# A change to a kernel

A Trainium2 kernel in Tile. Each change is traced through the code before it is run; then its result is given, and at the end why.

## The inputs

From the reference program:

~~~python
D_MODEL = 1024
BATCH = 1
SEQ = 512
DEPTH = 2
HEAD_DIM = 64
SWA_Q_HEADS = 8
SWA_KV_HEADS = 2
SWA_G = SWA_Q_HEADS // SWA_KV_HEADS
DSA_Q_HEADS = 8
DSA_KV_HEADS = 1
DSA_G = DSA_Q_HEADS // DSA_KV_HEADS
IDX_HEADS = 8
IDX_DIM = 32
TOPK_MAX = 256
WINDOW = 128
BLOCK = 128
ROPE_THETA = 10000.0
PLE_DIM = 256
MIX_WIDTH = (SWA_Q_HEADS + DSA_Q_HEADS) * HEAD_DIM
D_FF = -(-(8 * D_MODEL) // (3 * 256)) * 256
DN_ALPHA = (2 * DEPTH) ** 0.25
DN_BETA = (8 * DEPTH) ** -0.25
LN_EPS = 1e-5
NEG = -1e30
IN_SIZES = (SWA_Q_HEADS * HEAD_DIM, SWA_KV_HEADS * HEAD_DIM, SWA_KV_HEADS * HEAD_DIM,
            DSA_Q_HEADS * HEAD_DIM, DSA_KV_HEADS * HEAD_DIM, DSA_KV_HEADS * HEAD_DIM,
            IDX_HEADS * IDX_DIM, IDX_DIM, IDX_HEADS)
IN_COLS = sum(IN_SIZES)
kernel_name = "hymba_swa_sink_dsa_deepnorm_ple"
_drawn_inputs = setup_inputs
def setup_inputs(seed: int = 0) -> dict:
    key = jax.random.key(seed)
    ks = jax.random.split(key, 20)
    nrm = lambda k, shape, scale: jax.random.normal(k, shape, jnp.float32) * scale
    L = DEPTH
    offs = jax.random.randint(ks[2], (BATCH, 1), 0, 1024)
    positions = (offs + jnp.arange(SEQ)[None, :]).astype(jnp.int32)
    return {
        "x": nrm(ks[0], (BATCH, SEQ, D_MODEL), 1.0),
        "p": nrm(ks[1], (DEPTH, BATCH, SEQ, PLE_DIM), 1.0),
        "positions": positions,
        "ln_in_g": 1.0 + nrm(ks[3], (D_MODEL,), 0.02),
        "ln_in_b": nrm(ks[4], (D_MODEL,), 0.02),
        "w_in": nrm(ks[5], (L, D_MODEL, IN_COLS), D_MODEL ** -0.5),
        "attn_sinks": nrm(ks[6], (L, SWA_Q_HEADS), 0.5),
        "idx_k_g": 1.0 + nrm(ks[7], (L, IDX_DIM), 0.02),
        "idx_k_b": nrm(ks[8], (L, IDX_DIM), 0.02),
        "w_o": nrm(ks[9], (L, MIX_WIDTH, D_MODEL), DN_BETA * MIX_WIDTH ** -0.5),
        "ln1_g": 1.0 + nrm(ks[10], (L, D_MODEL), 0.02),
        "ln1_b": nrm(ks[11], (L, D_MODEL), 0.02),
        "w_gu": nrm(ks[12], (L, D_MODEL, 2 * D_FF), D_MODEL ** -0.5),
        "w_down": nrm(ks[13], (L, D_FF, D_MODEL), DN_BETA * D_FF ** -0.5),
        "w_pg": nrm(ks[14], (L, D_MODEL, D_MODEL), D_MODEL ** -0.5),
        "w_pp": nrm(ks[15], (L, PLE_DIM, D_MODEL), DN_BETA * PLE_DIM ** -0.5),
        "ln2_g": 1.0 + nrm(ks[16], (L, D_MODEL), 0.02),
        "ln2_b": nrm(ks[17], (L, D_MODEL), 0.02),
    }
def setup_inputs(seed=0):
    import zlib
    import numpy as np
    out = dict(_drawn_inputs(seed))
    spreads = {}
    factors = {'ln_in_g': 2.79, 'attn_sinks': 22.689, 'idx_k_g': 8.0, 'idx_k_b': 8.0, 'ln_in_b': 2.898}
    for name, (base, spread) in spreads.items():
        noise = np.random.default_rng([zlib.crc32(name.encode()), seed]).standard_normal(out[name].shape)
        drawn = base * np.exp(spread * noise) if base else spread * noise
        out[name] = __import__('jax').numpy.asarray(drawn.astype(out[name].dtype))
    for name, factor in factors.items():
        out[name] = (out[name] * factor).astype(out[name].dtype)
    return out
~~~

## The kernel

This version passes the check below.

~~~python
import math
from contextlib import ExitStack
import numpy as np
import concourse.bass as bass
import concourse.tile as tile
from concourse import mybir
from concourse._compat import with_exitstack
F32 = mybir.dt.float32
F32R = mybir.dt.float32r
I32 = mybir.dt.int32
AF = mybir.ActivationFunctionType
OP = mybir.AluOpType
L = 2
S = 512
D = 1024
NT = S // 128
KT = D // 128
HD = 64
NH = 8
IH = 8
ID = 32
TOPK = 128
FF = 2816
PD = 256
EPS = 1e-5
ALPHA = (2 * L) ** 0.25
NEG = -1e30
TAKEN = -3e38
THETA = 10000.0
QA, KA, QB, KB, QI, NIN = 0, 512, 768, 1280, 1408, 1704
NSLOT, NTMP = 28, 12
D_GI, D_K, D_Q, AHEAD = 8.0, 7.0, 7.0, 2
IDX_PACE, NSTART, R_MAIN, R_TOP = 1.2, 2, 0.6, 2e-3
QS = [("a", 0), ("a", 1), ("b", 0), ("b", 1)]
class Order:
    def __init__(self):
        self.now = 0.0
        self.held = []
    def later(self, delay, fn):
        self.held.append((self.now + delay, fn))
    def tick(self, cost):
        self.now += cost
        while self.held and self.held[0][0] <= self.now:
            self.held.pop(0)[1]()
    def flush(self):
        while self.held:
            self.held.pop(0)[1]()
    def run(self, *streams):
        live = [[0.0, n, g, r] for n, (g, r) in enumerate(streams)]
        while live:
            live.sort(key=lambda e: e[:2])
            for e in live:
                try:
                    c = next(e[2])
                except StopIteration:
                    live.remove(e)
                    break
                if c is not None:
                    c, pace = c if isinstance(c, tuple) else (c, c)
                    e[0] += pace / e[3]
                    self.tick(c)
                    break
            else:
                assert self.held, "every stream waits"
                self.held.pop(0)[1]()
@with_exitstack
def hybrid_kernel(ctx: ExitStack, tc: tile.TileContext, x, p, positions, ln_in_g, ln_in_b, w_in,
                  attn_sinks, idx_k_g, idx_k_b, w_o, ln1_g, ln1_b, w_gu, w_down, w_pg, w_pp,
                  ln2_g, ln2_b, inv_freq, out):
    nc = tc.nc
    PE, V, A, G, SP = nc.tensor, nc.vector, nc.scalar, nc.gpsimd, nc.sync
    const = ctx.enter_context(tc.tile_pool(name="const", bufs=1))
    wst = ctx.enter_context(tc.tile_pool(name="wst", bufs=3))
    wsp = ctx.enter_context(tc.tile_pool(name="wsp", bufs=5))
    slots = ctx.enter_context(tc.tile_pool(name="slots", bufs=NSLOT))
    tmp = ctx.enter_context(tc.tile_pool(name="tmp", bufs=NTMP))
    small = ctx.enter_context(tc.tile_pool(name="small", bufs=6))
    psum = ctx.enter_context(tc.tile_pool(name="psum", bufs=1, space=bass.MemoryType.PSUM))
    order = Order()
    def bank(tag, bufs, dt=F32):
        return psum.tile([128, 512], dt, name=tag, tag=tag, bufs=bufs)
    def acc():
        return bank("acc", 4)
    def slot(dt=F32R):
        return slots.tile([128, 512], dt, name="slot", tag="slot")
    def t2k(dt=F32):
        return tmp.tile([128, 512], dt, name="t2k", tag="t2k")
    def sm(n, name):
        return small.tile([128, n], F32, name=name, tag=name)
    def bcast_row(dst, src_ap, off, n):
        SP.dma_start(dst, bass.AP(tensor=src_ap.tensor, offset=src_ap.offset + off, ap=[[0, 128], [1, n]]))
    xt = []
    for t in range(NT):
        a = const.tile([128, D], F32, name=f"x{t}")
        SP.dma_start(a, x[0, t * 128:(t + 1) * 128, :])
        xt.append(a)
    gb = {}
    def load_gb(key, g_ap, b_ap, off):
        g_t = const.tile([128, D], F32, name="lng", tag="lng")
        b_t = const.tile([128, D], F32, name="lnb", tag="lnb")
        bcast_row(g_t, g_ap, off, D)
        bcast_row(b_t, b_ap, off, D)
        gb[key] = (g_t, b_t)
    load_gb("in", ln_in_g, ln_in_b, 0)
    wq = []
    def plan(a, *cols, extra=False):
        wq.append((a, cols, extra))
    def rows(w, k, a, c0, c1):
        return w[k * 128:(k + a) * 128, c0:c1]
    GROUPS = ((0, 6), (6, FF // 256))
    for l in range(L):
        for k in range(0, KT, 2):
            plan(2, rows(w_in[l], k, 2, QI, NIN))
        for k in range(0, KT, 2):
            plan(2, rows(w_in[l], k, 2, KA, KA + 256), rows(w_in[l], k, 2, KB, KB + 128))
        for c in (QA, QA + 256, QB, QB + 256):
            for k in range(0, KT, 4):
                plan(4, rows(w_in[l], k, 4, c, c + 256))
        for k0 in (0, 4):
            for h in range(2):
                for k in range(k0, k0 + 4, 2):
                    plan(2, rows(w_o[l], k, 2, h * 512, (h + 1) * 512))
        for lo, hi in GROUPS:
            for f in range(lo, hi):
                for c in (f * 256, FF + f * 256):
                    for k in range(0, KT, 4):
                        plan(4, rows(w_gu[l], k, 4, c, c + 256))
            for h in range(2):
                for f in range(lo, hi):
                    plan(2, rows(w_down[l], 2 * f, 2, h * 512, (h + 1) * 512))
        for h in range(2):
            for k in range(0, KT, 2):
                plan(2, rows(w_pg[l], k, 2, h * 512, (h + 1) * 512), extra=h == 1)
            plan(2, rows(w_pp[l], 0, 2, h * 512, (h + 1) * 512), extra=h == 1)
    wst_live, w_live = {}, {}
    W_AHEAD, ST_AHEAD = 5, 3
    wpos = dict(dma=0, split=0, use=0, room=W_AHEAD)
    def w_pump():
        while True:
            go = False
            if wpos["dma"] < len(wq) and wpos["dma"] < wpos["split"] + ST_AHEAD:
                a, cols, _ = wq[wpos["dma"]]
                n = sum(ap.shape[1] for ap in cols)
                st = wst.tile([128, 1024], F32, name="wst", tag="wst")
                sv = st[:, :a * n].rearrange("p (a n) -> p a n", a=a)
                o = 0
                for ap in cols:
                    SP.dma_start(sv[:, :, o:o + ap.shape[1]], ap.rearrange("(a p) n -> p a n", p=128))
                    o += ap.shape[1]
                wst_live[wpos["dma"]] = st
                wpos["dma"] += 1
                go = True
            if wpos["split"] < wpos["dma"] and (wpos["room"] or wq[wpos["split"]][2]):
                i = wpos["split"]
                a, cols, extra = wq[i]
                n = sum(ap.shape[1] for ap in cols)
                st = wst_live.pop(i)
                if extra:
                    w = [[slot() for _ in range(a)] for _ in range(2)]
                    for k in range(a):
                        A.copy(w[0][k], st[:, k * n:(k + 1) * n])
                        V.tensor_tensor(w[1][k], st[:, k * n:(k + 1) * n], w[0][k], OP.subtract)
                    w_live[i] = w
                else:
                    wpos["room"] -= 1
                    w = wsp.tile([128, 2, 1024], F32R, name="wsp", tag="wsp")
                    A.copy(w[:, 0, :a * n], st[:, :a * n])
                    G.tensor_tensor(w[:, 1, :a * n], st[:, :a * n], w[:, 0, :a * n], OP.subtract)
                    w = w[:, :, :a * n].rearrange("p s (a n) -> p s a n", a=a)
                    w_live[i] = [[w[:, r, k] for k in range(a)] for r in range(2)]
                wpos["split"] += 1
                go = True
            if not go:
                return
    def w_take():
        i = wpos["use"]
        wpos["use"] += 1
        assert i in w_live, (i, wpos)
        return w_live.pop(i)
    def w_rel():
        wpos["room"] += 1
        w_pump()
    w_pump()
    def mm3(o, sh, sl, mh, ml, start, stop):
        PE.matmul(o, sh, mh, start=start, stop=False)
        PE.matmul(o, sh, ml, start=False, stop=False)
        PE.matmul(o, sl, mh, start=False, stop=stop)
    jp = const.tile([128, 128], I32, name="jp")
    G.iota(jp, pattern=[[1, 128]], base=0, channel_multiplier=-1)
    idf = const.tile([128, 128], F32, name="idf")
    V.tensor_scalar(idf, jp, 0.0, None, op0=OP.is_equal)
    idr = const.tile([128, 128], F32R, name="idr")
    V.tensor_copy(idr, idf)
    causal = const.tile([128, S], F32, name="causal")
    G.memset(causal[:, :S - 128], 0.0)
    V.tensor_scalar(causal[:, S - 128:], jp, 0.0, NEG, op0=OP.is_gt, op1=OP.mult)
    win = const.tile([128, 256], F32, name="win")
    V.tensor_scalar(win[:, :128], jp, 0.0, NEG, op0=OP.is_le, op1=OP.mult)
    V.tensor_copy(win[:, 128:], causal[:, S - 128:])
    sink = const.tile([128, L, NH], F32, name="sink")
    bcast_row(sink.rearrange("p a b -> p (a b)"), attn_sinks, 0, L * NH)
    ikg = const.tile([128, L, ID], F32, name="ikg")
    ikb = const.tile([128, L, ID], F32, name="ikb")
    bcast_row(ikg.rearrange("p a b -> p (a b)"), idx_k_g, 0, L * ID)
    bcast_row(ikb.rearrange("p a b -> p (a b)"), idx_k_b, 0, L * ID)
    def rstd_of(var, n=1):
        v = sm(1, "lnv")
        s = sm(1, "lns")
        t = sm(1, "lnt")
        V.tensor_scalar(v, var, EPS, None, op0=OP.add)
        V.tensor_scalar(t.bitcast(I32), v.bitcast(I32), 1, None, op0=OP.logical_shift_right)
        V.tensor_scalar(s.bitcast(I32), t.bitcast(I32), -1.0, float(0x5F3759DF), op0=OP.mult, op1=OP.add)
        for _ in range(3):
            V.scalar_tensor_tensor(t, s, s, v, op0=OP.mult, op1=OP.mult)
            V.tensor_scalar(t, t, -0.5, 1.5, op0=OP.mult, op1=OP.add)
            V.tensor_tensor(s, s, t, OP.mult)
        return s
    stats = {}
    def ln_stats(t, h):
        if h == 0:
            stats[t] = small.tile([128, 2, 6], F32, name="bst", tag="bst")
        V.bn_stats(stats[t][:, h, :], xt[t][:, h * 512:(h + 1) * 512])
    def ln_apply(t, key):
        g_t, b_t = gb[key]
        mv = sm(2, "bmv")
        V.bn_aggr(mv, stats.pop(t))
        rs = rstd_of(mv[:, 1:2])
        nm = sm(1, "lnm")
        V.scalar_tensor_tensor(nm, mv[:, 0:1], -1.0, rs, op0=OP.mult, op1=OP.mult)
        c = slice(512, D)
        A.activation(xt[t][:, c], xt[t][:, c], AF.Identity, bias=nm, scale=rs)
        c = slice(0, 512)
        V.scalar_tensor_tensor(xt[t][:, c], xt[t][:, c], mv[:, 0:1], g_t[:, c], op0=OP.subtract, op1=OP.mult)
        V.scalar_tensor_tensor(xt[t][:, c], xt[t][:, c], rs, b_t[:, c], op0=OP.mult, op1=OP.add)
        c = slice(512, D)
        V.tensor_tensor(xt[t][:, c], xt[t][:, c], g_t[:, c], OP.mult)
        G.tensor_tensor(xt[t][:, c], xt[t][:, c], b_t[:, c], OP.add)
    fh = const.tile([128, KT, S], F32R, name="fh")
    fl = const.tile([128, KT, S], F32R, name="fl")
    def to_features(t):
        ts = slice(t * 128, (t + 1) * 128)
        for j in range(KT // 4):
            ps = bank("tp", 2)
            for i in range(4):
                k = 4 * j + i
                PE.transpose(ps[:, i * 128:(i + 1) * 128], xt[t][:, k * 128:(k + 1) * 128], idf)
            pv = ps.rearrange("p (a n) -> p a n", a=4)
            A.copy(fh[:, 4 * j:4 * j + 4, ts], pv)
            V.tensor_tensor(fl[:, 4 * j:4 * j + 4, ts], pv, fh[:, 4 * j:4 * j + 4, ts], OP.subtract)
    for t in range(NT):
        for h in range(2):
            ln_stats(t, h)
        ln_apply(t, "in")
    posi = const.tile([128, NT], I32, name="posi")
    SP.dma_start(posi, bass.AP(tensor=positions.tensor, offset=positions.offset, ap=[[1, 128], [128, NT]]))
    invf = const.tile([128, 48], F32, name="invf")
    bcast_row(invf, inv_freq, 0, 48)
    posf = const.tile([128, NT], F32, name="posf")
    V.tensor_copy(posf, posi)
    cos64 = const.tile([128, NT, 64], F32, name="cos64")
    sin64 = const.tile([128, NT, 64], F32, name="sin64")
    cos32 = const.tile([128, NT, 32], F32, name="cos32")
    sin32 = const.tile([128, NT, 32], F32, name="sin32")
    def split_bits(v, bits):
        e = math.floor(math.log2(abs(v)))
        q = 2.0 ** (e - bits + 1)
        return math.floor(v / q) * q
    def rotary():
        n = NT * 48
        ang, kk, aa = t2k(), t2k(), t2k()
        a3 = ang[:, :n].rearrange("p (t f) -> p t f", t=NT)
        V.tensor_tensor(a3, posf[:, :, None].to_broadcast([128, NT, 48]),
                        invf[:, None, :].to_broadcast([128, NT, 48]), OP.mult)
        magic = 1.5 * 2.0 ** 23
        for period, bits, terms in ((2 * math.pi * 4096, 7, 6), (2 * math.pi, 11, 4)):
            V.tensor_scalar(kk[:, :n], ang[:, :n], 1.0 / period, magic, op0=OP.mult, op1=OP.add)
            V.tensor_scalar(kk[:, :n], kk[:, :n], magic, None, op0=OP.subtract)
            rest = period
            for i in range(terms):
                c = split_bits(rest, bits) if i < terms - 1 else float(np.float32(rest))
                rest -= c
                V.scalar_tensor_tensor(ang[:, :n], kk[:, :n], -c, ang[:, :n], op0=OP.mult, op1=OP.add)
        lim = 3.1415925
        V.tensor_scalar(ang[:, :n], ang[:, :n], lim, -lim, op0=OP.min, op1=OP.max)
        V.tensor_scalar(kk[:, :n], ang[:, :n], -1.0, None, op0=OP.mult)
        V.tensor_tensor(kk[:, :n], kk[:, :n], ang[:, :n], OP.max)
        V.tensor_scalar(kk[:, :n], kk[:, :n], -1.0, math.pi / 2, op0=OP.mult, op1=OP.add)
        A.activation(aa[:, :n], ang[:, :n], AF.Sin)
        A.activation(kk[:, :n], kk[:, :n], AF.Sin)
        s3 = aa[:, :n].rearrange("p (t f) -> p t f", t=NT)
        c3 = kk[:, :n].rearrange("p (t f) -> p t f", t=NT)
        for c_t, s_t, f0, h in ((cos64, sin64, 0, 32), (cos32, sin32, 32, 16)):
            V.tensor_copy(c_t[:, :, :h], c3[:, :, f0:f0 + h])
            V.tensor_copy(c_t[:, :, h:], c3[:, :, f0:f0 + h])
            V.tensor_copy(s_t[:, :, h:], s3[:, :, f0:f0 + h])
            V.tensor_scalar(s_t[:, :, :h], s3[:, :, f0:f0 + h], -1.0, None, op0=OP.mult)
    rotary()
    def rope(src, t, n, d, hi, lo, dup):
        h = d // 2
        c_t, s_t = (cos64, sin64) if d == 64 else (cos32, sin32)
        t1 = t2k()[:, :n * d].rearrange("p (n d) -> p n d", n=n)
        t2 = t2k()[:, :n * d].rearrange("p (n d) -> p n d", n=n)
        V.tensor_tensor(t1, src, c_t[:, t, None, :].to_broadcast([128, n, d]), OP.mult)
        V.tensor_tensor(t2[:, :, :h], src[:, :, h:], s_t[:, t, None, :h].to_broadcast([128, n, h]), OP.mult)
        V.tensor_tensor(t2[:, :, h:], src[:, :, :h], s_t[:, t, None, h:].to_broadcast([128, n, h]), OP.mult)
        G.tensor_tensor(t1, t1, t2, OP.add)
        s = t1 if dup == 1 else t1[:, :, None, :].to_broadcast([128, n, dup, d])
        A.copy(hi, s)
        G.tensor_tensor(lo, s, hi, OP.subtract)
    def turn(dst, src, n):
        ps = bank("tp", 2, F32R)
        for i in range(n):
            PE.transpose(ps[:, i * 128:(i + 1) * 128], src[:, i * 128:(i + 1) * 128], idr)
        A.copy(dst, ps[:, :n * 128])
    ALL = ((0, 1), (2, 3))
    TAIL = ((0, 1), (2,), (3,))
    def tok(t):
        return slice(t * 128, (t + 1) * 128)
    def from_f(t, k):
        return fh[:, k, tok(t)], fl[:, k, tok(t)]
    def take(n):
        return [w_take() for _ in range(n)]
    def project(ws, n, blocks, lhs, done, last, nk=KT):
        a = nk // len(ws)
        ps = [acc() for _ in blocks]
        for k in range(nk):
            wh, wl = (ws[k // a][r][k % a] for r in range(2))
            for i, t in enumerate(blocks):
                xh, xl = lhs(t, k)
                mm3(ps[i][:, :n], xh, xl, wh, wl, k == 0, k == nk - 1)
            if last and k % a == a - 1:
                w_rel()
            yield 3 * len(blocks) * 0.218 * n / 512
        for i, t in enumerate(blocks):
            done(t, ps[i])
    for l in range(L):
        kT = {(c, s): slot() for c in range(3) for s in range(2)}
        kiT = slot()
        qiT, qT, work, wi, vt, ma = {}, {}, {}, {}, {}, {}
        ready = set()
        def gi_out(t, ps):
            st, mv = sm(6, "kst6"), sm(2, "kmv")
            V.bn_stats(st, ps[:, 256:288])
            V.bn_aggr(mv, st)
            rs = rstd_of(mv[:, 1:2])
            kn = sm(ID, "kn")
            V.scalar_tensor_tensor(kn, ps[:, 256:288], mv[:, 0:1], ikg[:, l], op0=OP.subtract, op1=OP.mult)
            V.scalar_tensor_tensor(kn, kn, rs, ikb[:, l], op0=OP.mult, op1=OP.add)
            ks = slot()
            iv = ks[:, :128].rearrange("p (s u d) -> p s u d", s=2, u=2)
            rope(kn[:, None, :], t, 1, ID, iv[:, None, 0], iv[:, None, 1], 2)
            qs = []
            if t > 0:
                wi[t] = small.tile([128, IH], F32, name="wi", tag="wi", bufs=4)
                V.tensor_scalar(wi[t], ps[:, 288:296], IH ** -0.5 * ID ** -0.5, None, op0=OP.mult)
                qs = [slot(), slot()]
                r1 = ps[:, :256].rearrange("p (n d) -> p n d", n=IH)
                for j in range(2):
                    qv = qs[j].rearrange("p (n u s d) -> p n u s d", n=4, u=2, s=2)
                    rope(r1[:, 4 * j:4 * j + 4], t, 4, ID, qv[:, :, :, 0], qv[:, :, :, 1], 2)
            def turns():
                turn(kiT[:, tok(t)], ks, 1)
                for j, q in enumerate(qs):
                    qiT[t, j] = slot()
                    turn(qiT[t, j], q, 4)
                ready.add(("i", t))
                order.tick(0.6)
            order.later(D_GI, turns)
        def kv_out(t, ps):
            vt[t] = slot(F32)
            G.memset(vt[t][:, :448], 0.0)
            kss = []
            for c0, n, o in ((0, 2, 0), (2, 1, 256)):
                ks = slot()
                kv = ks[:, :n * 256].rearrange("p (n s u d) -> p n s u d", n=n, s=2, u=2)
                rope(ps[:, o:o + n * 64].rearrange("p (n d) -> p n d", n=n), t, n, HD, kv[:, :, 0], kv[:, :, 1], 2)
                for i in range(n):
                    v = o + (n + i) * 64
                    A.copy(vt[t][:, 64 + 128 * (c0 + i):128 * (c0 + i + 1)], ps[:, v:v + 64])
                kss.append((c0, n, ks))
            def turns():
                for c0, n, ks in kss:
                    pt = bank("tp", 2, F32R)
                    for i in range(2 * n):
                        PE.transpose(pt[:, i * 128:(i + 1) * 128], ks[:, i * 128:(i + 1) * 128], idr)
                    for i in range(2 * n):
                        A.copy(kT[c0 + i // 2, i % 2][:, tok(t)], pt[:, i * 128:(i + 1) * 128])
                ready.add(("k", t))
                order.tick(0.4)
            order.later(D_K, turns)
        def q_out(kind, g):
            def f(t, ps):
                qs = slot()
                qv = qs.rearrange("p (n s d) -> p n s d", n=4, s=2)
                rope(ps[:, :256].rearrange("p (n d) -> p n d", n=4), t, 4, HD, qv[:, :, 0], qv[:, :, 1], 1)
                def turns():
                    qo = slot()
                    turn(qo, qs, 4)
                    qT[kind, t, g] = qo
                    ready.add((kind, t, g))
                    order.tick(0.3)
                order.later(D_Q, turns)
            return f
        def wait(*keys):
            while not all(k in ready for k in keys):
                yield None
        def index():
            for t in range(1, NT):
                yield from wait(*[("i", b) for b in range(t + 1)])
                nk = (t + 1) * 128
                work[t] = const.tile([128, nk], F32, name=f"work{t}", tag=f"work{t}")
                for h in range(IH):
                    ps = bank("sc", 2)
                    PE.matmul(ps[:, :nk], qiT[t, h // 4][:, (h % 4) * 128:(h % 4 + 1) * 128], kiT[:, :nk],
                              start=True, stop=True)
                    r = t2k()
                    A.activation(r[:, :nk], ps[:, :nk], AF.Relu)
                    V.scalar_tensor_tensor(work[t], r[:, :nk], wi[t][:, h:h + 1],
                                           causal[:, S - nk:] if h == 0 else work[t], op0=OP.mult, op1=OP.add)
                    yield 0.22 * nk / 512, IDX_PACE
                ready.add(("w", t))
        def topk():
            for t in range(1, NT):
                yield from wait(("w", t))
                w = work[t]
                for _ in range(TOPK // 8):
                    m8 = sm(8, "m8")
                    V.max(m8, w)
                    V.match_replace(w, m8, w, TAKEN)
                    yield 1e-3
                V.tensor_scalar(w, w, TAKEN / 2, NEG, op0=OP.is_gt, op1=OP.mult)
                ready.add(("s", t))
        def scores(kind, t, g, st):
            if kind == "a":
                k0, nk, c = max(0, t - 1) * 128, (256 if t else 128), g
                mask = win if t else win[:, 128:]
                yield from wait((kind, t, g), *[("k", b) for b in range(max(2, t + 1))])
            else:
                k0, nk, c = 0, (t + 1) * 128, 2
                yield from wait((kind, t, g), *[("k", b) for b in range(max(2, t + 1))], *[("s", t)] * (t > 0))
                mask = work[t] if t else causal[:, S - 128:]
            nn = max(nk, 256)
            per = 512 // nn
            mx, ng, sums = sm(4, "mx"), sm(4, "ng"), sm(4, "sums")
            es = []
            for j in range(4):
                if j % per == 0:
                    ps, e = bank("sc", 2), t2k()
                o = j % per * nn
                for s in range(2):
                    PE.matmul(ps[:, o:o + nn], qT[kind, t, g][:, j * 128:(j + 1) * 128], kT[c, s][:, k0:k0 + nn],
                              start=(s == 0), stop=(s == 1))
                es.append(e[:, o:o + nk])
                V.tensor_tensor_reduce(es[j], ps[:, o:o + nk], mask, HD ** -0.5, -3e38, op0=OP.add, op1=OP.max,
                                       accum_out=mx[:, j:j + 1])
                yield 0.44 * nn / 512
            if kind == "a":
                sk = sink[:, l, 4 * g:4 * g + 4]
                V.tensor_tensor(mx, mx, sk, OP.max)
            V.tensor_scalar(ng, mx, -1.0, None, op0=OP.mult)
            for j in range(4):
                A.activation(es[j], es[j], AF.Exp, bias=ng[:, j:j + 1], scale=1.0, accum_out=sums[:, j:j + 1])
            if kind == "a":
                ek = sm(4, "ek")
                V.tensor_tensor(ek, sk, ng, OP.add)
                A.activation(ek, ek, AF.Exp)
                V.tensor_tensor(sums, sums, ek, OP.add)
            V.reciprocal(sums, sums)
            rb = small.tile([128, 256], F32, name="rb", tag="rb", bufs=3)
            V.tensor_copy(rb.rearrange("p (j d) -> p j d", j=4), sums[:, :, None].to_broadcast([128, 4, 64]))
            st.extend([es, rb, k0 // 128, nk // 128])
        def values(kind, t, g, st):
            es, rb, b0, nb = st
            c = g if kind == "a" else 2
            o = acc()[:, :256].rearrange("p (a n) -> p a n", a=2)
            pts = {}
            if kind == "b":
                yield from wait("x read")
            def pv(b):
                for u in range(2):
                    f = 64 + 128 * c - 64 * u
                    PE.matmul(o, vt[b0 + b][:, f:f + 128], pts[b][:, u], start=b == 0 and u == 0,
                              stop=b == nb - 1 and u == 1)
            for b in range(nb):
                ps = bank("tp", 2)
                for j in range(4):
                    PE.transpose(ps[:, j * 128:(j + 1) * 128], es[j][:, b * 128:(b + 1) * 128], idf)
                pt = t2k()
                A.copy(pt, ps)
                pts[b] = pt.rearrange("p (a u n) -> p u a n", a=2, u=2)
                yield 0.44
                if b:
                    pv(b - 1)
                    yield 0.87
            pr = bank("tp", 2)
            for a in range(2):
                PE.transpose(pr[:, a * 128:(a + 1) * 128], rb[:, a * 128:(a + 1) * 128], idf)
            tt = t2k()
            rr, of = (tt[:, i * 256:(i + 1) * 256].rearrange("p (a n) -> p a n", a=2) for i in range(2))
            A.copy(rr, pr[:, :256].rearrange("p (a n) -> p a n", a=2))
            yield 0.44
            pv(nb - 1)
            yield 0.87
            V.tensor_tensor(of, o, rr, OP.mult)
            if kind == "a":
                m = ma[t, g] = slot().rearrange("p (s a n) -> p s a n", s=2, a=2)
                hi, lo = m[:, 0], m[:, 1]
            else:
                k = 4 + 2 * g
                hi, lo = fh[:, k:k + 2, tok(t)], fl[:, k:k + 2, tok(t)]
            A.copy(hi, of)
            G.tensor_tensor(lo, of, hi, OP.subtract)
            ready.add(("m" + kind, t, g))
        units = [("a", t, g) for g in range(2) for t in range(NT)] + [("b", t, g) for t in range(NT) for g in range(2)]
        def attention():
            st = {}
            for i in range(len(units) + AHEAD):
                gs = []
                if i < len(units):
                    st[i] = []
                    gs.append(scores(*units[i], st[i]))
                if i >= AHEAD:
                    gs.append(values(*units[i - AHEAD], st.pop(i - AHEAD)))
                while gs:
                    none = True
                    for g in list(gs):
                        try:
                            c = next(g)
                        except StopIteration:
                            gs.remove(g)
                            none = False
                            continue
                        if c is not None:
                            none = False
                            yield c
                    if none:
                        yield None
        def res_out(h, scale, norm=None, stat=False):
            c = slice(h * 512, (h + 1) * 512)
            def f(t, ps):
                if scale is None:
                    V.tensor_tensor(xt[t][:, c], ps, xt[t][:, c], OP.add)
                else:
                    V.scalar_tensor_tensor(xt[t][:, c], xt[t][:, c], scale, ps, op0=OP.mult, op1=OP.add)
                if stat:
                    ln_stats(t, h)
                if norm is not None:
                    ln_apply(t, norm)
            return f
        def from_ma(t, k):
            m = ma[t, k // 2]
            return m[:, 0, k % 2], m[:, 1, k % 2]
        def queries(kind, g):
            ws = take(2)
            for b in ALL:
                yield from project(ws, 256, b, from_f, q_out(kind, g), b is ALL[-1])
        def start():
            ws = take(4)
            for t in range(NT):
                if l == 0 or t == 3:
                    to_features(t)
                    yield 0.9
                yield from project(ws, 296, (t,), from_f, gi_out, t == 3)
            ws = take(4)
            for b in ALL:
                yield from project(ws, 384, b, from_f, kv_out, b is ALL[-1])
            for q in QS[:NSTART]:
                yield from queries(*q)
        def rest():
            for q in QS[NSTART:]:
                yield from queries(*q)
            ready.add("x read")
            yield from wait(*[("ma", t, g) for t in range(NT) for g in range(2)])
            for h in range(2):
                ws = take(2)
                for b in ALL:
                    yield from project(ws, 512, b, from_ma, res_out(h, ALPHA), b is ALL[-1], 4)
        order.run((start(), 1.0), (index(), 1.0))
        order.run((rest(), R_MAIN), (attention(), 1.0), (topk(), R_TOP))
        order.flush()
        load_gb(("1", l), ln1_g, ln1_b, l * D)
        wo = [take(2), take(2)]
        def last_o():
            for b in TAIL:
                for h in range(2):
                    yield from project(wo[h], 512, b, lambda t, k: from_f(t, k + 4),
                                       res_out(h, None, ("1", l) if h == 1 else None, True), b is TAIL[-1], 4)
        order.run((last_o(), 1.0))
        load_gb(("2", l), ln2_g, ln2_b, l * D)
        def gate_up(first):
            ps = {}
            ws = take(4)
            if first:
                to_features(0)
                to_features(1)
            for r in ((0, 256), (256, 512)) if first else ((0, 512),):
                for j in range(2):
                    for f in range(2):
                        if (j, f) not in ps:
                            ps[j, f] = acc()
                    for k in range(KT):
                        wh, wl = (ws[2 * j + k // 4][s][k % 4] for s in range(2))
                        for f in range(2):
                            fs = slice(f * 128, (f + 1) * 128)
                            mm3(ps[j, f][:, r[0]:r[1]], wh[:, fs], wl[:, fs],
                                fh[:, k, r[0]:r[1]], fl[:, k, r[0]:r[1]], k == 0, k == KT - 1)
                        if r[1] == 512 and k % 4 == 3:
                            w_rel()
                    if first and r[0] == 0:
                        to_features(2 + j)
            hs = []
            for f in range(2):
                a, b = t2k(), t2k()
                A.activation(a, ps[0, f], AF.Silu)
                V.tensor_tensor(b, ps[1, f], a, OP.mult)
                h = [slot(), slot()]
                A.copy(h[0], b)
                V.tensor_tensor(h[1], b, h[0], OP.subtract)
                hs.append(h)
            return hs
        for gi, (lo, hi) in enumerate(GROUPS):
            hs = []
            for f in range(lo, hi):
                hs += gate_up(f == 0)
                if gi == 1 and f == lo:
                    pT = {}
                    for k in range(2):
                        ps = bank("tp", 2)
                        for t in range(NT):
                            o = t % 2 * 256 + k * 128
                            PE.transpose(ps[:, tok(t)], pin[t // 2][:, o:o + 128], idf)
                        pT[k] = [slot(), slot()]
                        A.copy(pT[k][0], ps)
                        V.tensor_tensor(pT[k][1], ps, pT[k][0], OP.subtract)
            if gi == 0:
                pin = [slot(F32), slot(F32)]
                for i in range(2):
                    SP.dma_start(pin[i].rearrange("p (t n) -> p t n", t=2),
                                 p[l, 0, i * 256:(i + 1) * 256].rearrange("(t p) n -> p t n", p=128))
            for h in range(2):
                ps = [acc() for _ in range(NT)]
                n = len(hs)
                for j in range(n):
                    if j % 2 == 0:
                        w = w_take()
                    for t in range(NT):
                        mm3(ps[t], hs[j][0][:, tok(t)], hs[j][1][:, tok(t)], w[0][j % 2], w[1][j % 2],
                            j == 0, j == n - 1)
                    if j % 2 == 1:
                        w_rel()
                for t in range(NT):
                    res_out(h, ALPHA if gi == 0 else None)(t, ps[t])
        wg = [take(5) if h == 0 else None for h in range(2)]
        for b in TAIL:
            for h in range(2):
                if wg[h] is None:
                    wg[h] = take(5)
                ws = wg[h]
                c = slice(h * 512, (h + 1) * 512)
                ps = [acc() for _ in b]
                pq = [bank("sc", 2) for _ in b]
                for k in range(KT):
                    w = ws[k // 2]
                    for i, t in enumerate(b):
                        mm3(ps[i], *from_f(t, k), w[0][k % 2], w[1][k % 2], k == 0, k == KT - 1)
                    if b is TAIL[-1] and h == 0 and k % 2 == 1:
                        w_rel()
                for k in range(2):
                    w = ws[4]
                    for i, t in enumerate(b):
                        mm3(pq[i], pT[k][0][:, tok(t)], pT[k][1][:, tok(t)], w[0][k], w[1][k], k == 0, k == 1)
                if b is TAIL[-1] and h == 0:
                    w_rel()
                for i, t in enumerate(b):
                    a = t2k()
                    A.activation(a, ps[i], AF.Sigmoid)
                    V.tensor_tensor(a, pq[i], a, OP.mult)
                    V.tensor_tensor(xt[t][:, c], xt[t][:, c], a, OP.add)
                    ln_stats(t, h)
                    if h == 1:
                        ln_apply(t, ("2", l))
                        if l == L - 1:
                            SP.dma_start(out[0, tok(t), :], xt[t])
            if l < L - 1 and b == (2,):
                to_features(0)
                to_features(1)
        if l < L - 1:
            to_features(2)
_INS = ["x", "p", "positions", "ln_in_g", "ln_in_b", "w_in", "attn_sinks", "idx_k_g", "idx_k_b", "w_o",
        "ln1_g", "ln1_b", "w_gu", "w_down", "w_pg", "w_pp", "ln2_g", "ln2_b"]
def kernel(**inputs):
    import concourse.bacc as _bacc
    from concourse.bass_utils import run_bass_kernel_spmd as _run
    nc = _bacc.Bacc("TRN2", target_bir_lowering=False, num_devices=1)
    arrays, args = {}, []
    ins = [(n, np.ascontiguousarray(np.asarray(inputs[n]))) for n in _INS]
    inv = np.concatenate([THETA ** -(np.arange(h, dtype=np.float32) / np.float32(h)).astype(np.float64)
                          for h in (HD // 2, ID // 2)]).astype(np.float32)
    for name, a in ins + [("inv_freq", inv)]:
        arrays[f"in_{name}_dram"] = a
        args.append(nc.dram_tensor(f"in_{name}_dram", a.shape, mybir.dt.from_np(a.dtype), kind="ExternalInput").ap())
    o = nc.dram_tensor("out_0_dram", (1, S, D), F32, kind="ExternalOutput").ap()
    with tile.TileContext(nc) as tc:
        hybrid_kernel(tc, *args, o)
    r = _run(nc, [arrays], core_ids=[0])
    return r.results[0]["out_0_dram"]
~~~

## The check

Each version is built for the chip and then run in the instruction-level simulator with its race detector on. The run must end, and the outputs must be finite and agree with the reference within bounds. A version can fail by a data race, a semaphore race, a deadlock, NaN or inf, wrong values, a read of memory that it has not written, or a refusal by the build. The simulator fills memory that was never written with NaN and refuses most reads of bytes that still belong to an earlier tile. Tile gives a tile its slot at its first write; tiles of one tag take their slots in the order in which the code first writes them, while other ready work may be reordered; a deadlock over slots is found when the kernel is built. The race detector takes semaphore waits and drains, with what follows from them, as order. Queue order serves between TensorE's matmuls and transposes, except in the row-tile case below; on another engine it does not order a compute instruction's write after an earlier compute instruction's read, whatever the distance. It also counts as data races, when nothing orders them, two engines on one PSUM bank and 32-partition quadrant, reads included; two matmuls from different row tiles of one tiling mode into one bank and quadrant; and two Pool instructions in which different Q7 cores both read or both write the same 16 partitions, the cores being counted from each operand's start partition. A wait on an engine's compute instruction covers its earlier compute instructions. Most reads of SBUF or PSUM bytes last written under another tensor's name are refused, padding included.

## Change 1, to the kernel above

~~~diff
--- before.py
+++ after.py
@@ -30,7 +30,7 @@
 QA, KA, QB, KB, QI, NIN = 0, 512, 768, 1280, 1408, 1704
 NSLOT, NTMP = 28, 12
 D_GI, D_K, D_Q, AHEAD = 8.0, 7.0, 7.0, 2
-IDX_PACE, NSTART, R_MAIN, R_TOP = 1.2, 2, 0.6, 2e-3
+IDX_PACE, NSTART, R_MAIN, R_TOP = 1.2, 2, 0.6, 1e-3
 QS = [("a", 0), ("a", 1), ("b", 0), ("b", 1)]
 class Order:
     def __init__(self):
@@ -74,11 +74,11 @@
     wsp = ctx.enter_context(tc.tile_pool(name="wsp", bufs=5))
     slots = ctx.enter_context(tc.tile_pool(name="slots", bufs=NSLOT))
     tmp = ctx.enter_context(tc.tile_pool(name="tmp", bufs=NTMP))
-    small = ctx.enter_context(tc.tile_pool(name="small", bufs=6))
+    small = ctx.enter_context(tc.tile_pool(name="small", bufs=4))
     psum = ctx.enter_context(tc.tile_pool(name="psum", bufs=1, space=bass.MemoryType.PSUM))
     order = Order()
     def bank(tag, bufs, dt=F32):
-        return psum.tile([128, 512], dt, name=tag, tag=tag, bufs=bufs)
+        return psum.tile([128, 512], dt, name="bank", tag="bank", bufs=8)
     def acc():
         return bank("acc", 4)
     def slot(dt=F32R):
@@ -91,9 +91,14 @@
         SP.dma_start(dst, bass.AP(tensor=src_ap.tensor, offset=src_ap.offset + off, ap=[[0, 128], [1, n]]))
     xt = []
     for t in range(NT):
-        a = const.tile([128, D], F32, name=f"x{t}")
-        SP.dma_start(a, x[0, t * 128:(t + 1) * 128, :])
-        xt.append(a)
+        xt.append(const.tile([128, D], F32, name=f"x{t}"))
+    def load_x(t):
+        SP.dma_start(xt[t], x[0, t * 128:(t + 1) * 128, :])
+    load_x(0)
+    posi = const.tile([128, NT], I32, name="posi")
+    SP.dma_start(posi, bass.AP(tensor=positions.tensor, offset=positions.offset, ap=[[1, 128], [128, NT]]))
+    invf = const.tile([128, 48], F32, name="invf")
+    bcast_row(invf, inv_freq, 0, 48)
     gb = {}
     def load_gb(key, g_ap, b_ap, off):
         g_t = const.tile([128, D], F32, name="lng", tag="lng")
@@ -102,6 +107,7 @@
         bcast_row(b_t, b_ap, off, D)
         gb[key] = (g_t, b_t)
     load_gb("in", ln_in_g, ln_in_b, 0)
+    load_x(1)
     wq = []
     def plan(a, *cols, extra=False):
         wq.append((a, cols, extra))
@@ -181,6 +187,8 @@
         wpos["room"] += 1
         w_pump()
     w_pump()
+    load_x(2)
+    load_x(3)
     def mm3(o, sh, sl, mh, ml, start, stop):
         PE.matmul(o, sh, mh, start=start, stop=False)
         PE.matmul(o, sh, ml, start=False, stop=False)
@@ -204,14 +212,18 @@
     bcast_row(ikg.rearrange("p a b -> p (a b)"), idx_k_g, 0, L * ID)
     bcast_row(ikb.rearrange("p a b -> p (a b)"), idx_k_b, 0, L * ID)
     def rstd_of(var, n=1):
-        v = sm(1, "lnv")
-        s = sm(1, "lns")
-        t = sm(1, "lnt")
+        v = sm(n, f"lnv{n}")
+        s = sm(n, f"lns{n}")
+        t = sm(n, f"lnt{n}")
         V.tensor_scalar(v, var, EPS, None, op0=OP.add)
         V.tensor_scalar(t.bitcast(I32), v.bitcast(I32), 1, None, op0=OP.logical_shift_right)
         V.tensor_scalar(s.bitcast(I32), t.bitcast(I32), -1.0, float(0x5F3759DF), op0=OP.mult, op1=OP.add)
         for _ in range(3):
-            V.scalar_tensor_tensor(t, s, s, v, op0=OP.mult, op1=OP.mult)
+            if n == 1:
+                V.scalar_tensor_tensor(t, s, s, v, op0=OP.mult, op1=OP.mult)
+            else:
+                V.tensor_tensor(t, s, s, OP.mult)
+                V.tensor_tensor(t, t, v, OP.mult)
             V.tensor_scalar(t, t, -0.5, 1.5, op0=OP.mult, op1=OP.add)
             V.tensor_tensor(s, s, t, OP.mult)
         return s
@@ -220,7 +232,7 @@
         if h == 0:
             stats[t] = small.tile([128, 2, 6], F32, name="bst", tag="bst")
         V.bn_stats(stats[t][:, h, :], xt[t][:, h * 512:(h + 1) * 512])
-    def ln_apply(t, key):
+    def ln_apply(t, key, last=False):
         g_t, b_t = gb[key]
         mv = sm(2, "bmv")
         V.bn_aggr(mv, stats.pop(t))
@@ -232,9 +244,13 @@
         c = slice(0, 512)
         V.scalar_tensor_tensor(xt[t][:, c], xt[t][:, c], mv[:, 0:1], g_t[:, c], op0=OP.subtract, op1=OP.mult)
         V.scalar_tensor_tensor(xt[t][:, c], xt[t][:, c], rs, b_t[:, c], op0=OP.mult, op1=OP.add)
+        if last:
+            SP.dma_start(out[0, t * 128:(t + 1) * 128, c], xt[t][:, c])
         c = slice(512, D)
         V.tensor_tensor(xt[t][:, c], xt[t][:, c], g_t[:, c], OP.mult)
-        G.tensor_tensor(xt[t][:, c], xt[t][:, c], b_t[:, c], OP.add)
+        (V if last else G).tensor_tensor(xt[t][:, c], xt[t][:, c], b_t[:, c], OP.add)
+        if last:
+            SP.dma_start(out[0, t * 128:(t + 1) * 128, c], xt[t][:, c])
     fh = const.tile([128, KT, S], F32R, name="fh")
     fl = const.tile([128, KT, S], F32R, name="fl")
     def to_features(t):
@@ -247,14 +263,12 @@
             pv = ps.rearrange("p (a n) -> p a n", a=4)
             A.copy(fh[:, 4 * j:4 * j + 4, ts], pv)
             V.tensor_tensor(fl[:, 4 * j:4 * j + 4, ts], pv, fh[:, 4 * j:4 * j + 4, ts], OP.subtract)
-    for t in range(NT):
+    def ln_in(t):
         for h in range(2):
             ln_stats(t, h)
         ln_apply(t, "in")
-    posi = const.tile([128, NT], I32, name="posi")
-    SP.dma_start(posi, bass.AP(tensor=positions.tensor, offset=positions.offset, ap=[[1, 128], [128, NT]]))
-    invf = const.tile([128, 48], F32, name="invf")
-    bcast_row(invf, inv_freq, 0, 48)
+    ln_in(0)
+    ln_in(1)
     posf = const.tile([128, NT], F32, name="posf")
     V.tensor_copy(posf, posi)
     cos64 = const.tile([128, NT, 64], F32, name="cos64")
@@ -295,15 +309,21 @@
             V.tensor_copy(s_t[:, :, h:], s3[:, :, f0:f0 + h])
             V.tensor_scalar(s_t[:, :, :h], s3[:, :, f0:f0 + h], -1.0, None, op0=OP.mult)
     rotary()
-    def rope(src, t, n, d, hi, lo, dup):
+    ln_in(2)
+    ln_in(3)
+    def rope(src, t, n, d, hi, lo, dup, each=False):
         h = d // 2
         c_t, s_t = (cos64, sin64) if d == 64 else (cos32, sin32)
+        if each:
+            c_t, s_t = c_t[:, t:t + n], s_t[:, t:t + n]
+        else:
+            c_t, s_t = (q[:, t, None, :].to_broadcast([128, n, d]) for q in (c_t, s_t))
         t1 = t2k()[:, :n * d].rearrange("p (n d) -> p n d", n=n)
         t2 = t2k()[:, :n * d].rearrange("p (n d) -> p n d", n=n)
-        V.tensor_tensor(t1, src, c_t[:, t, None, :].to_broadcast([128, n, d]), OP.mult)
-        V.tensor_tensor(t2[:, :, :h], src[:, :, h:], s_t[:, t, None, :h].to_broadcast([128, n, h]), OP.mult)
-        V.tensor_tensor(t2[:, :, h:], src[:, :, :h], s_t[:, t, None, h:].to_broadcast([128, n, h]), OP.mult)
-        G.tensor_tensor(t1, t1, t2, OP.add)
+        V.tensor_tensor(t1, src, c_t, OP.mult)
+        V.tensor_tensor(t2[:, :, :h], src[:, :, h:], s_t[:, :, :h], OP.mult)
+        V.tensor_tensor(t2[:, :, h:], src[:, :, :h], s_t[:, :, h:], OP.mult)
+        V.tensor_tensor(t1, t1, t2, OP.add)
         s = t1 if dup == 1 else t1[:, :, None, :].to_broadcast([128, n, dup, d])
         A.copy(hi, s)
         G.tensor_tensor(lo, s, hi, OP.subtract)
@@ -338,17 +358,16 @@
         kiT = slot()
         qiT, qT, work, wi, vt, ma = {}, {}, {}, {}, {}, {}
         ready = set()
+        kin, kmv = {}, {}
         def gi_out(t, ps):
-            st, mv = sm(6, "kst6"), sm(2, "kmv")
+            u = t % 2
+            if u == 0:
+                kin[t] = sm(2 * ID, "kin").rearrange("p (u d) -> p u d", u=2)
+                kmv[t] = sm(4, "kmv").rearrange("p (u d) -> p u d", u=2)
+            st = sm(6, "kst6")
+            A.copy(kin[t - u][:, u], ps[:, 256:288])
             V.bn_stats(st, ps[:, 256:288])
-            V.bn_aggr(mv, st)
-            rs = rstd_of(mv[:, 1:2])
-            kn = sm(ID, "kn")
-            V.scalar_tensor_tensor(kn, ps[:, 256:288], mv[:, 0:1], ikg[:, l], op0=OP.subtract, op1=OP.mult)
-            V.scalar_tensor_tensor(kn, kn, rs, ikb[:, l], op0=OP.mult, op1=OP.add)
-            ks = slot()
-            iv = ks[:, :128].rearrange("p (s u d) -> p s u d", s=2, u=2)
-            rope(kn[:, None, :], t, 1, ID, iv[:, None, 0], iv[:, None, 1], 2)
+            V.bn_aggr(kmv[t - u][:, u], st)
             qs = []
             if t > 0:
                 wi[t] = small.tile([128, IH], F32, name="wi", tag="wi", bufs=4)
@@ -358,8 +377,20 @@
                 for j in range(2):
                     qv = qs[j].rearrange("p (n u s d) -> p n u s d", n=4, u=2, s=2)
                     rope(r1[:, 4 * j:4 * j + 4], t, 4, ID, qv[:, :, :, 0], qv[:, :, :, 1], 2)
+            if u == 1:
+                t0 = t - 1
+                kn, mv = kin[t0], kmv[t0]
+                rs = rstd_of(mv[:, :, 1], 2)
+                for i in range(2):
+                    V.scalar_tensor_tensor(kn[:, i], kn[:, i], mv[:, i, 0:1], ikg[:, l], op0=OP.subtract, op1=OP.mult)
+                    V.scalar_tensor_tensor(kn[:, i], kn[:, i], rs[:, i:i + 1], ikb[:, l], op0=OP.mult, op1=OP.add)
+                ks = slot()
+                iv = ks[:, :256].rearrange("p (t s u d) -> p t s u d", t=2, s=2, u=2)
+                rope(kn, t0, 2, ID, iv[:, :, 0], iv[:, :, 1], 2, each=True)
             def turns():
-                turn(kiT[:, tok(t)], ks, 1)
+                if u == 1:
+                    turn(kiT[:, t0 * 128:(t + 1) * 128], ks, 2)
+                    ready.add(("ki", t0))
                 for j, q in enumerate(qs):
                     qiT[t, j] = slot()
                     turn(qiT[t, j], q, 4)
@@ -406,7 +437,7 @@
                 yield None
         def index():
             for t in range(1, NT):
-                yield from wait(*[("i", b) for b in range(t + 1)])
+                yield from wait(("i", t), *[("ki", b) for b in range(0, t + 1, 2)])
                 nk = (t + 1) * 128
                 work[t] = const.tile([128, nk], F32, name=f"work{t}", tag=f"work{t}")
                 for h in range(IH):
@@ -678,9 +709,7 @@
                     V.tensor_tensor(xt[t][:, c], xt[t][:, c], a, OP.add)
                     ln_stats(t, h)
                     if h == 1:
-                        ln_apply(t, ("2", l))
-                        if l == L - 1:
-                            SP.dma_start(out[0, tok(t), :], xt[t])
+                        ln_apply(t, ("2", l), l == L - 1)
             if l < L - 1 and b == (2,):
                 to_features(0)
                 to_features(1)
~~~

### Trace

1. The hunks in order:
   - `R_TOP` goes from 2e-3 to 1e-3.
   - Pool `small` goes from 6 to 4 bufs.
   - PSUM tags acc/tp/sc (4+2+2) become one tag `bank` with 8 bufs.
   - The DMAs of x, `posi` and `invf` are reordered.
   - `rstd_of` gets width-n tiles, and n=2 uses two `tensor_tensor`.
   - `ln_apply(last)` stores each half separately and adds the second half on V.
   - The `ln_in` calls are split around `rotary()`.
   - `rope` gets `each`, broadcasts before slicing, and moves one add from G to V.
   - `gi_out` pairs the index keys of two blocks through `kin` and `kmv`, with one `ks` of 256 columns.
   - `index` waits on `("ki", b)`.
   - The final store moves into `ln_apply`.

2. `R_TOP`. A topk yield advances its virtual time by 1e-3/1e-3 = 1.0 instead of 0.5. One t takes 16 yields, so s1, s2 and s3 come at about 16, 32 and 48. An "a" unit costs about 0.88 + 3.06, so eight reach about 31. The b units of t=2 start near 43 and those of t=3 near 55, after their masks. If a mask were late, `scores` yields None and topk still runs, since every `("w", t)` was added in the previous `order.run`. "every stream waits" is not reached.

3. `small` at 4. Is any tag live more than 4 times?
   - `bst`: `last_o` with b=(0,1) holds two between h=0 and h=1; `ln_in` holds one.
   - `mx`, `ng`, `sums`, `ek`: one unit's scores run at a time, and `sums` dies at the copy into `rb`.
   - `rb` keeps bufs=3 and `wi` keeps bufs=4.
   - `kin` and `kmv` have two per layer; `m8` one at a time.
   All fit, and the pool shrinks.

4. One PSUM tag. 8 × 2 KiB is 16 KiB, the whole partition, as 4+2+2 was. Simultaneous holders:
   - `gate_up` holds 4 accumulators plus a transpose bank or two.
   - The final stage holds 2 `ps` + 2 `pq`, plus transposes.
   - Attention holds 1 `o`, up to 2 score banks and up to 2 transpose banks, beside 2 of `project`.
   None exceeds 8.

5. The common tag now forces first writes in code order across the three uses. Can that close a cycle with tag `t2k` (12)? Take scores of b t=3 g=1 beside values of b t=2 g=1. `es` of the units t=2 g=1 and t=3 g=0 holds 4+4, then e1, pt0, e2, pt1 make 12. e3 is the 13th, and pt0 is freed by `pv(0)`, later in the code. `pv(0)` first writes `o`, which in bank order now comes after the score bank of e3. That bank is written by PE and needs only `qT` and `kT`. So the score bank and then `o` get their banks, pt0 is released and e3 is written.

6. The next trip: e4 waits again, with 8 `es`, e1..e3 and pt1 live. The transposes of block b=2 write a bank after the score bank of e4. Held are `o`, that score bank, the transpose bank and at most 2 of `project`, that is 5 of 8. Those transposes are the last readers of the t=2 g=1 `es`, so slots come free. `res_out` uses no `t2k`, so main's banks drain as well. The query projections with `rope` end near virtual time 35, before this stage. No cycle.

7. Can bank contents or accumulate bits go stale under the new reuse? Each group still opens with `start=True`: `k == 0`, `s == 0`, `j == 0`, `b == 0 and u == 0`, and a literal `start=True` in `index`. Two score groups sharing a bank run one after the other, so clearing bits does not hurt the finished one. The Trainium skill's PSUM page says a first matmul clears bits, not data, and here nothing later accumulates on the finished columns. Reads stay inside written columns: `A.copy(pt, ps)` follows 4 transposes, `pr[:, :256]` follows 2, and `ps[:, o:o + nk]` lies within `nn`. Handing a bank on waits for all accessors of the released tile.

8. Moved DMAs. `load_x(0)` and `load_x(1)` precede `ln_in(0)` and `ln_in(1)`, and `load_x(2)`, `load_x(3)` follow `w_pump()` but precede `ln_in(2)`. `posi` and `invf` are written before `V.tensor_copy(posf, posi)` and `rotary()`. The `lng`/`lnb` tiles are replaced only at `load_gb(("1", 0), ...)`, after all four `ln_in`. The x tiles keep distinct names.

9. `rstd_of(mv[:, :, 1], 2)`. `mv` is [128,2,2], so the view is [128,2] with step 2, matching `v`. t = s·s, then t·v equals the fused form. `rs[:, i:i + 1]` and `mv[:, i, 0:1]` are [128,1] scalars. Everything starts at partition 0, so no two SBUF inputs differ in quadrant.

10. `ln_apply(last)`. The first store reads columns 0..511 after both V ops; later V ops write 512..1023. The second store follows the V add. The DRAM halves are disjoint and together cover the row. Nothing writes `xt` afterwards.

11. `rope`. The generator's tuple `(c_t, s_t)` is evaluated before rebinding. The broadcast view [128,n,d] has step 0 in the middle, and slicing `[:, :, :h]` gives the same elements as slicing first. With `each`, `cos32[:, t0:t0 + 2]` is [128,2,32], the right rows for blocks t0 and t0+1. The V add takes two SBUF inputs in place, elementwise.

12. Key pairing. At t=0, u=0: `kin[0]` and `kmv[0]` are made and row 0 written. At t=1, row 1 is written and both are normalized, t0=0. `iv` is 2·2·2·32 = 256 columns: per block hi,hi,lo,lo, as before. `hi` is `iv[:, :, 0]`, [128,2,2,32], matching the broadcast of t1. `turn(kiT[:, 0:256], ks, 2)` transposes columns 0..127 and 128..255 to blocks 0 and 1. At t=3, t0=2 gives 256..511. For u=0, `turns` never touches `t0` or `ks`. ScalarE and VectorE both read bank `ps`; they are accessors of one tile, which the framework serializes by bank.

13. `index`. t=1 waits ki0 and reads 256 columns. t=2 waits `range(0, 3, 2)` = 0, 2 and reads 384; t=3 waits the same and reads 512. All columns are written by then. `("i", t)` covers `qiT[t, j]`. If start ends first, held `turns` still fire.

14. Does the later t=2 index overfill 28 slots? A generous bound in the first run is kT 6, kiT 1, vt 4, qiT 4, kv `ks` 4, queries 8, which is 27, with one more during a turn. Really qiT is gone before the queries pile up, since index catches up near virtual time 29. In the second run: kT 6, vt 4, `ma` and remaining "a" queries 8, "b" 8, plus one, 27. `ks` of the index keys falls from 4 to 2 per layer. It fits.

15. Nothing found fails. The riskiest new access is the shared bank tag under `t2k` pressure; it closes because `pv(b - 1)` needs only `o`, reachable with banks to spare. Slicing a broadcast view is a lesser risk. The forecast is that the version passes.

Verdict before the run: it passes the check (chance of passing: 88 in 100).

### Result

The version passed the check.

## Why change 1 passed

A near version read memory that it had not written, or went out of bounds:

~~~text
RuntimeError: Attempt to read data for sbuf tensor slot_299 (id: 75) accessed memory that's partially uninitialized
~~~

From that version to this one:

~~~diff
--- before.py
+++ after.py
@@ -391,4 +391,5 @@
                 if u == 1:
                     turn(kiT[:, t0 * 128:(t + 1) * 128], ks, 2)
+                    ready.add(("ki", t0))
                 for j, q in enumerate(qs):
                     qiT[t, j] = slot()
@@ -437,5 +438,5 @@
         def index():
             for t in range(1, NT):
-                yield from wait(*[("i", b) for b in range(t + 1)])
+                yield from wait(("i", t), *[("ki", b) for b in range(0, t + 1, 2)])
                 nk = (t + 1) * 128
                 work[t] = const.tile([128, nk], F32, name=f"work{t}", tag=f"work{t}")
~~~

Pairing delays `kiT`. Block t0's columns are no longer written by its own `turns`; they come with the odd block, through `turn(kiT[:, t0 * 128:(t + 1) * 128], ks, 2)` under `u == 1`. The even block's `turns` still adds `("i", t)`.

At t=2 the index matmul reads `kiT[:, :nk]` with nk = 384, while columns 256 to 383 are written only in the `turns` of block 3. That closure is held for `D_GI` = 8.0 after block 3's projection, so it can be issued after block 2's. The near version waited only on `("i", 0)`, `("i", 1)` and `("i", 2)`, so the matmul could be issued over unwritten columns. A framework that orders accesses by the written program cannot wait for a write that comes later in it.

The message fits: an SBUF tensor from tag `slot`, "partially uninitialized". It is likely `kiT`, since the two versions differ only in this key and the wait on it; the message names no reader.

Here `ready.add(("ki", t0))` follows the turn, and `range(0, t + 1, 2)` gives 0 for t=1 and 0, 2 for t=2 and t=3. All `nk` columns are therefore issued first. The deciding rule, that a read needs its write earlier in the code, comes from the code and the message.

On a chip. No chip run of this version is shown, and a pass in the simulator leaves that open.

The trace in hindsight. The forecast was right. Steps 12 and 13 decided it: they put blocks 2 and 3 in one turn and the wait on 0, 2 for t=2.

Step 2 is false in its times for attention; those for s1, s2 and s3 hold. "eight reach about 31": six units cost 3.94 and the two of t=0 cost 2.63, so 28.9. "near 43": 12 scores (10.6) and ten values (25.4) give about 35.9. "near 55, after their masks": about 44.7, before s3 at 48. The case closes only by its fallback: `scores` yields None and topk runs on.

Step 14 rested on estimates of `slots` in flight. The build settles that, and the shared bank tag under the 12 `t2k` buffers.

To carry over. When a write of a shared tile is batched over two blocks and issued from a deferred closure, check that each reader waits on a key added after the batched write, covering every column it reads, rather than on the old per-block key.
